# A change to a kernel

A Trainium2 kernel in raw Bass. Each change is traced through the code before it is run; then its result is given, and at the end why.

## The inputs

From the reference program:

~~~python
D_MODEL = 2048
BATCH = 1
SEQ = 1024
DEPTH = 1
DEC_BATCH = 1
DEC_SEQ = 64
PAST_LEN = 128
CHUNK = 64
D_SSM = D_MODEL // 2
D_ATT = D_MODEL // 2
D_INNER = D_SSM + D_ATT
SSM_GROUP = 16
N_GROUPS = D_SSM // SSM_GROUP
STATE_DIM = 64
HEAD_DIM = 128
N_HEADS = D_ATT // HEAD_DIM
Q_BLOCK = 128
D_PROJ = 2 * D_SSM + 4 * D_ATT + N_HEADS
EPS = 1e-6
F_BIAS_INIT = 3.0
DT_MIN = 0.001
DT_MAX = 0.1
kernel_name = "hymba_s5_fox_streaming_encoder"
~~~

The reference program's inputs, by name, type and shape:

~~~text
x_prompt: float32 [1, 1024, 2048]
x_sample: float32 [1, 64, 2048]
cache_k: float32 [1, 1, 128, 8, 128]
cache_v: float32 [1, 1, 128, 8, 128]
cache_logf: float32 [1, 1, 128, 8]
state_ssm_re: float32 [1, 1, 64, 64]
state_ssm_im: float32 [1, 1, 64, 64]
norm_gain: float32 [1, 2048]
w_in: float32 [1, 2048, 6152]
b_f: float32 [1, 8]
q_norm_gain: float32 [1, 128]
k_norm_gain: float32 [1, 128]
ssm_log_dt: float32 [1, 64]
ssm_a_re: float32 [1, 64, 64]
ssm_a_im: float32 [1, 64, 64]
ssm_b_re: float32 [1, 64, 64, 16]
ssm_b_im: float32 [1, 64, 64, 16]
ssm_c_re: float32 [1, 64, 16, 64]
ssm_c_im: float32 [1, 64, 16, 64]
ssm_d: float32 [1, 64, 16]
w_glu: float32 [1, 1024, 1024]
b_glu: float32 [1, 1024]
ssm_out_norm: float32 [1, 1024]
att_out_norm: float32 [1, 1024]
w_out: float32 [1, 2048, 2048]
~~~

## The kernel

This version passes the check below. Parts that the changes do not touch are left out, as marked.

~~~python
import math
from contextlib import ExitStack
import concourse.bass as bass
import concourse.mybir as mybir
D_MODEL, SEQ, DEC, PAST = 2048, 1024, 64, 128
D_SSM = D_ATT = 1024
NH, HD = 8, 128
NG, GC, NP = 64, 16, 64
D_PROJ = 2 * D_SSM + 4 * D_ATT + NH
EPS = 1e-6
P = 128
TOK = SEQ + DEC
KT = D_MODEL // P
TT = SEQ // P + 1
# ... lines 15 to 24 left out
CT = SEQ + PAST + DEC
# ... lines 26 to 31 left out
def build_kernel(nc, x_prompt, x_sample, cache_k, cache_v, cache_logf, state_ssm_re, state_ssm_im,
# ... lines 33 to 37 left out
    f32, r32, bf16, i32 = mybir.dt.float32, mybir.dt.float32r, mybir.dt.bfloat16, mybir.dt.int32
    ALU, ACT, AX = mybir.AluOpType, mybir.ActivationFunctionType, mybir.AxisListType
    ds = bass.ds
    V, S, G, T = nc.vector, nc.scalar, nc.gpsimd, nc.tensor
# ... lines 42 to 54 left out
    def pool_of(stack):
        def sb(name, shape, dt=f32):
            return stack.enter_context(nc.sbuf_tensor(name, shape, dt))
# ... lines 58 to 77 left out
    zg_s = scratch("zg_s", [D_SSM, TOK])
    zs_s = scratch("zs_s", [D_SSM, TOK])
    ya_s = scratch("ya_s", [D_ATT, TOK])
    ys_s = scratch("ys_s", [D_SSM, TOK])
    nc_s = scratch("nc_s", [NH, SEQ + PAST + DEC])
    w_in_v = w_in[0].rearrange("(k p) n -> p k n", p=P)
    w_glu_v = w_glu[0].rearrange("(k p) n -> p k n", p=P)
    w_out_v = w_out[0].rearrange("(k p) n -> p k n", p=P)
    with ctx:
        sb = pool_of(ctx)
        ident = sb("ident", [P, P])
        identb = sb("identb", [P, P], bf16)
        maskb = sb("maskb", [P, P], bf16)
        ones = sb("ones", [P, P])
        delta = sb("delta", [P, GC])
        vec = sb("vec", [P, 34])
        epsc = sb("epsc", [P, 1])
        tabs = sb("tabs", [P, 1])
        wraw = sb("wraw", [P, RAW, PIECE, P])
        whi = sb("whi", [P, SPL, PIECE, P], r32)
        wlo = sb("wlo", [P, SPL, PIECE, P], r32)
        GB = ctx.enter_context(nc.psum_tensor("GB", [P, 3 * 512], f32))
        TB = ctx.enter_context(nc.psum_tensor("TB", [P, 5 * 512], f32))
# ... lines 101 to 107 left out
        class Weights:
# ... lines 109 to 118 left out
            def split_hi(self, m, s, loads):
                S.wait_ge(self.w_in[s % RAW], 16 * loads)
                S.wait_ge(self.mm, m + 1)
                S.copy(whi[:, s % SPL], wraw[:, s % RAW]).then_inc(self.hi, 1)
            def split_lo(self, m, s):
                V.wait_ge(self.hi, m + 1)
                V.tensor_tensor(wlo[:, s % SPL], wraw[:, s % RAW], whi[:, s % SPL].bitcast(f32),
                                ALU.subtract).then_inc(self.lo, 1)
# ... lines 127 to 148 left out
        with ExitStack() as st:
# ... lines 150 to 193 left out
            with nc.Block() as block:
                @block.sync
                def _(sp):
# ... lines 197 to 232 left out
                    sp.dma_start(logf_sample[0, 0], lt[0:DEC, TT - 1]).then_inc(e["out"], 16)
# ... lines 234 to 254 left out
                def _(act):
                    act.wait_ge(ident_done, 2)
                    o = Order(act, "act_order")
                    def x_square(m):
# ... lines 259 to 267 left out
                        S.activation(ssq[0:n, m, 2:3], ssq[0:n, m, 0:1], ACT.Sqrt).then_inc(sqrt_done, 1)
# ... lines 269 to 341 left out
                def _(dve):
# ... lines 343 to 360 left out
                    def x_rest(m):
                        n = rows[m]
                        for b in range(4):
                            dve.wait_ge(x_hi, 4 * m + b + 1)
                            tb = TB[:, b * 512:(b + 1) * 512].rearrange("p (k t) -> p k t", k=4)[:, :, 0:n]
                            V.tensor_tensor(XL[:, 4 * b:4 * b + 4, m * P:m * P + n], tb,
                                            XH[:, 4 * b:4 * b + 4, m * P:m * P + n].bitcast(f32),
                                            ALU.subtract).then_inc(x_lo, 1)
# ... lines 369 to 516 left out
        with ExitStack() as st:
# ... lines 518 to 565 left out
            with nc.Block() as block:
# ... lines 567 to 702 left out
                def _(dve):
# ... lines 704 to 736 left out
                    def take_u(tile):
                        dve.wait_ge(W.done[1], tile + 1)
                        V.tensor_copy(cols(UZ, 1), group(GB, 1)).then_inc(e["gd"], 1)
                    th = lambda i: TR[:, i].rearrange("p a b -> p (a b)")
                    tr = lambda i: th(i).unsqueeze(1).to_broadcast([P, 2, 4 * SC])
                    def body(j, at, last):
                        for s in range(HP if last else 0, NPC):
# ... lines 744 to 770 left out
                            if s == at["s"]:
# ... lines 772 to 777 left out
                                V.tensor_tensor(SS[:, 0], M1[:, 0], M2[:, 1], ALU.subtract).then_inc(e["g_done"], 1)
# ... lines 779 to 788 left out
                            if s == at["h"]:
# ... lines 790 to 794 left out
                                V.tensor_tensor(H[NP:P, 0::2, 1:HC], h4(SS, 1, 0), h4(M2, 0, 0), ALU.subtract).then_inc(e["h_dve"], 1)
# ... lines 796 to 892 left out
                def _(pe):
                    pe.wait_ge(e["zero_done"], 3)
                    W.credit("pe")
                    def body(j, at, last):
                        for s in range(HP if last else 0, NPC):
# ... lines 898 to 905 left out
                            if s == 0 or (last and s == HP):
                                def free(b):
                                    pe.wait_ge(e["ga"], 5 * j + 1 + b)
                                    if b == 1:
                                        pe.wait_ge(e["gd"], j + 1)
                            elif s == HP:
                                def free(b):
                                    if b == 1:
                                        pe.wait_ge(e["gd"], j + 2)
                                    else:
                                        pe.wait_ge(e["ga"], 5 * j + 4 + b // 2)
                            k = PIECE * (s % HP)
                            W.multiply(number(j, s), s, k, k == 0, k == KT - PIECE, free=free)
                            if s == at["st1"]:
                                pe.wait_ge(e["ls_act"], j + 1)
                                pe.wait_ge(e["ls_dve"], j + 1)
                                pe.wait_ge(e["ga"], 5 * j + 3)
                                pe.wait_ge(e["gd"], j + 1)
# ... lines 924 to 979 left out
                                                      ident[0:NBS, 0:NBS])
                                ins.then_inc(e["z_mm"], 1)
                                pe.wait_ge(e["fb_ready"], j + 1)
                                T.transpose(TB[0:16, 4 * 512:4 * 512 + P], FB[:], ident[:]).then_inc(e["fin_mm"], 1)
                    for s in range(HP):
                        W.multiply(s, s, PIECE * s, s == 0, s == HP - 1)
                    with pe.Fori(0, NJ - 1) as j:
# ... lines 987 to 996 stand in the diff
            NCB = sbp("NCB", [P, CT])
            PR = sbp("PR", [P, SEQ])
            PT = sbp("PT", [P, SEQ])
            CK, CV, KPT = sbp("CK", [PAST, P]), sbp("CV", [PAST, P]), sbp("KPT", [P, PAST])
            qg = sbp("qg", [P, 1])
            mx, nmx, rsum, rrec = (sbp(n, [P, 1]) for n in ("mx", "nmx", "rsum", "rrec"))
            W = Weights("att", w_in_v, XH, XL)
            NPC = 4 * KT // PIECE
# ... lines 1005 to 1011 stand in the diff
            ZH, ZL = XH[:, 0:KG], XL[:, 0:KG]
            YH, YL = XH, XL
# ... lines 1014 to 1020 stand in the diff
            XO = (VT, KO)
            NCH = D_MODEL // P
            HPC = KG // PIECE
            NPO = 2 * HPC
            GLU0 = NH * NPC
            OUT0 = GLU0 + KG * GP
            zin = [sem(f"att_zin{k}") for k in range(KG)]
            yain = [sem(f"att_yain{k}") for k in range(KG - 1)]
            ysin = [sem(f"att_ysin{k}") for k in range(KG - 1)]
            onames = ("yahi", "yalo", "yshi", "yslo", "ss", "ms", "rt", "rr", "dg", "bc_mm", "bc", "ea", "es", "ot", "t_mm", "add",
# ... lines 1031 to 1036 left out
            def raw(slot):
# ... lines 1038 to 1043 left out
            SQ_AT = {8: (0, QR), 19: (1, KR)}
            SS_AT = {9: (0, 4), 20: (1, 7)}
# ... lines 1046 to 1049 left out
            RW = TOK // REC
# ... lines 1051 to 1054 left out
            def keys(i):
                return (P * (i + 1), P) if i < NR - 1 else (PAST + DEC, DEC)
            def row_at(s, at):
                return ROWS[at.index(s)], at.index(s)
            with nc.Block() as block:
                @block.sync
                def _(sp):
# ... lines 1062 to 1067 left out
                    def load_z(k):
                        sp.wait_ge(W.mm, W.multiplied(GLU0 - NPC // 4 + k // PIECE))
                        sp.dma_start(raw(XL[:, k]), zg_s[k * P:(k + 1) * P, :]).then_inc(zin[k], 16)
                    def load_ya(k):
                        sp.wait_ge(W.mm, W.multiplied(GLU0 - NPC // 4 + (KG + k) // PIECE))
                        sp.wait_ge(e["y_out"], 16 * (k + 1))
                        sp.dma_start(raw(XL[:, KG + k]), ya_s[k * P:(k + 1) * P, :]).then_inc(yain[k], 16)
                    def load_ys(k):
                        sp.wait_ge(W.mm, W.multiplied(OUT0 - GP + k // PIECE))
                        sp.wait_ge(e["ys_out"], 16 * (k + 1))
                        sp.dma_start(raw(XL[:, k]), ys_s[k * P:(k + 1) * P, :]).then_inc(ysin[k], 16)
# ... lines 1079 to 1097 left out
                def _(pool):
                    G.memset(SQA[:], 0.0).then_inc(e["init"], 1)
                    pool.wait_ge(e["init"], 1)
                    def part(h, gemm, att, ha):
                        if att:
                            pool.wait_ge(e["y"], NR * (ha + 1))
                            stand(pool, "pool")
                            if gemm:
                                pool.dma_start(ya_s[ds(ha * P, P), :], ZR[:]).then_inc(e["y_out"], 16)
                            pool.wait_ge(e["ysq"], ha + 1)
                            G.tensor_tensor(SQA[:], SQA[:], (SQ if gemm else QG)[:], ALU.add).then_inc(e["sqa"], 1)
                            pool.wait_ge(e["sqa"], ha + 1)
                        if gemm:
                            pool.wait_ge(e["qn_r"], h + 1)
                            if att:
                                pool.wait_ge(e["s_mm"], NR * (ha + 1))
                            stand(pool, "pool")
                            G.tensor_copy(QN[:], QR[:]).then_inc(e["qn"], 1)
                            if att:
                                pool.wait_ge(e["o_mm"], NR * (ha + 1))
                                pool.wait_ge(e["nmx"], NR * (ha + 1))
# ... lines 1119 to 1121 left out
                            pool.dma_start(NCB[:], nc_s[ds(h, 1), :].to_broadcast([P, CT])).then_inc(e["in"], 16)
                            for n, src, po, so in (("v", VT, v_prompt, v_sample), ("k", KO, k_prompt, k_sample)):
# ... lines 1124 to 1128 left out
                                pool.dma_start(so[0, 0].rearrange("p h d -> p (h d)")[:, ds(h * P, P)],
                                               src[0:DEC, TT - 1]).then_inc(e[n + "_out"], 16)
# ... lines 1131 to 1133 left out
                    def finish_glu(n):
                        pool.wait_ge(e["yg"], n + 1)
                        if n < KG - 1:
                            pool.dma_start(ys_s[n * P:(n + 1) * P, :], SG[:]).then_inc(e["ys_out"], 16)
                        pool.wait_ge(e["sqg"], n + 1)
                        if n:
                            G.tensor_tensor(SQS[:], SQS[:], QG[:], ALU.add).then_inc(e["sqs"], 1)
                        else:
                            G.tensor_copy(SQS[:], QG[:]).then_inc(e["sqs"], 1)
                        pool.wait_ge(e["sqs"], n + 1)
                    for n in range(KG):
                        if n == 0:
                            pool.wait_ge(e["v_mm"], NH)
                            pool.wait_ge(e["k_out"], 32 * NH)
                        else:
                            pool.wait_ge(e["yg"], n)
                        pool.dma_start(ZG[:], zg_s[n * P:(n + 1) * P, :]).then_inc(e["zs_in"], 16)
                        pool.dma_start(ZS, zs_s[n * P:(n + 1) * P, :]).then_inc(e["zs_in"], 16)
# ... lines 1152 to 1154 left out
                    pool.wait_ge(e["v_out"], 32 * NH)
                    def residual(n, b, turn):
# ... lines 1157 to 1161 left out
                        pool.dma_start(XO[b][0:DEC, TT - 1], x_sample[0][:, ds(n * P, P)]).then_inc(f[f"x_in{b}"], 16)
# ... lines 1163 to 1166 left out
                    def store(n, b):
# ... lines 1168 to 1171 left out
                        pool.dma_start(y_sample[0][:, ds(n * P, P)], XO[b][0:DEC, TT - 1]).then_inc(f[f"o_out{b}"], 16)
                    residual(0, 0, None)
                    finish_glu(KG - 1)
                    pool.wait_ge(e["k_out"], 32 * NH)
# ... lines 1176 to 1179 left out
                            store(2 * i + b, b)
                            residual(2 * i + b + 2, b, i + 1)
                            join(2 * i + b + 1, 1 - b)
                    store(NCH - 2, 0)
                    join(NCH - 1, 1)
                    store(NCH - 1, 1)
                    for b in range(2):
# ... lines 1187 to 1192 stand in the diff
                    def table(func):
                        o.then(S.activation(tabs[:], epsc[:], func))
                    def square_glu(n):
                        act.wait_ge(e["yg"], n + 1)
                        if n:
                            act.wait_ge(e["sqs"], n)
                        if n == KG - 1:
                            act.wait_ge(e["sqa"], NH)
                        S.activation(QG[:], SG[:], ACT.Square).then_inc(e["sqg"], 1)
                    def split_z(k):
                        act.wait_ge(zin[k], 16)
                        S.copy(ZH[:, k], raw(XL[:, k])).then_inc(e["zhi"], 1)
                    def split_ya(k):
                        if k < KG - 1:
                            act.wait_ge(yain[k], 16)
                            S.activation(YH[:, KG + k], raw(XL[:, KG + k]), ACT.Copy, scale=vec[:, 24 + k:25 + k]).then_inc(f["yahi"], 1)
                        else:
                            act.wait_ge(e["y"], NR * NH)
                            S.activation(YH[:, KG + k], ZR[:], ACT.Copy, scale=vec[:, 24 + k:25 + k]).then_inc(f["yahi"], 1)
                    def split_ys(k):
                        if k < KG - 1:
                            act.wait_ge(ysin[k], 16)
                            S.activation(YH[:, k], raw(XL[:, k]), ACT.Copy, scale=vec[:, 16 + k:17 + k]).then_inc(f["yshi"], 1)
                        else:
                            act.wait_ge(e["yg"], KG)
                            act.wait_ge(W.mm, W.multiplied(OUT0 - 1))
                            S.activation(YH[:, k], SG[:], ACT.Copy, scale=vec[:, 16 + k:17 + k]).then_inc(f["yshi"], 1)
                    def part(h, gemm, att, ha):
                        last = isinstance(h, int) and h == NH - 1
                        for s in range(NPC):
# ... lines 1223 to 1225 left out
                            if not gemm and s in YA_AT:
                                split_ya(YA_AT[s])
                            if not gemm and s % GP == GP - 1:
                                n = s // GP
                                if n:
                                    act.wait_ge(e["ys_out"], 16 * n)
                                for b in range(3):
# ... lines 1233 to 1236 left out
                                    S.activation(cols(SG, b), group(GB, b), ACT.Sigmoid, bias=vec[:, 8 + n:9 + n]
                                                 ).then_inc(e["sig"], 1)
                                table(ACT.Exp)
                            if gemm and s in (7, 15, 23):
                                raw = {7: QR, 15: KR, 23: VR}[s]
                                if s == 7 and att:
                                    act.wait_ge(e["qn"], h)
                                act.wait_ge(W.done[0], 4 * h + s // 8 + 1)
                                S.copy(cols(raw, 0), group(GB, 0)).then_inc(e["ga"], 1)
                                act.wait_ge(W.mm, W.multiplied(h * NPC + s))
                                S.copy(cols(raw, 2), group(GB, 2)).then_inc(e["ga"], 1)
                            if gemm and s == NPC - 1:
                                if att:
                                    act.wait_ge(e["y_out"], 16 * h)
                                for b in range(3):
# ... lines 1252 to 1255 left out
                                    S.activation(cols(ZR, b), group(GB, b), ACT.Silu).then_inc(e["ga"], 1)
                            if gemm:
                                m = s + SPL
                                W.split_hi(h * NPC + m, m, h * (NPC // RAW) + m // RAW + 1)
                            else:
                                m = NH * NPC + s + SPL
                                W.split_hi(m, m, m // RAW + 1)
                            if gemm and s in RT_AT:
                                w = RT_AT[s]
# ... lines 1265 to 1271 stand in the diff
                                i, p = row_at(s, S_AT)
                                w, n = keys(i)
                                act.wait_ge(e["nmx"], NR * ha + p + 1)
                                S.activation(PR[0:n, 0:w], PR[0:n, 0:w], ACT.Exp, bias=nmx[0:n],
                                             accum_out=rsum[0:n]).then_inc(e["exp"], 1)
                            if att and s == KPT_AT:
                                act.wait_ge(e["kpt_mm"], ha + 1)
                                S.copy(KPT[:], TB[:, 1024:1024 + PAST]).then_inc(e["kpt"], 1)
                            if att and s in T_AT:
                                i, p = row_at(s, T_AT)
                                act.wait_ge(e["pt_mm"], NR * ha + p + 1)
                                if i < NR - 1:
                                    b = min(i + 1, 4) * P
                                    S.copy(PT[:, 0:b], TB[:, 1024:1024 + b]).then_inc(e["pt_act"], 1)
                                else:
                                    S.copy(PT[:, 0:DEC], TB[:, 1024:1024 + DEC])
                                    S.copy(PT[0:DEC, P:P + DEC], TB[0:DEC, 1024 + P:1024 + P + DEC]).then_inc(e["pt_act"], 1)
                            if gemm and s in SQ_AT:
                                w, raw = SQ_AT[s]
# ... lines 1291 to 1301 stand in the diff
                                    act.wait_ge(e["kn"], h + 1)
                                else:
                                    act.wait_ge(e["sqs"], KG - 1)
                                S.activation((SQ if gemm else QG)[:], ZR[:], ACT.Square).then_inc(e["ysq"], 1)
                            if gemm and s == KT_AT:
                                act.wait_ge(e["k_mm"], h + 1)
                                act.wait_ge(e["k_out"], 32 * h)
                                S.copy(KO[:, 0:4], TB[:, 0:512].rearrange("p (m d) -> p m d", m=4))
                                S.copy(KO[0:DEC, TT - 1], TB[0:DEC, 4 * 512:4 * 512 + P]).then_inc(e["k_act"], 1)
                            if not gemm and s % GP == GP - 2:
                                table(ACT.Sigmoid)
                            if not gemm and s % GP == 0 and s:
                                square_glu(s // GP - 1)
                            if gemm and s == NPC - 2:
                                table(ACT.Silu)
                            if gemm and s == VT_AT:
                                act.wait_ge(e["v_mm"], h + 1)
                                act.wait_ge(e["v_out"], 32 * h)
                                S.copy(VT[:, 0:4], TB[:, 1024:1536].rearrange("p (m d) -> p m d", m=4))
                                S.copy(VT[0:DEC, TT - 1], TB[0:DEC, 4 * 512:4 * 512 + P]).then_inc(e["v_act"], 1)
# ... lines 1322 to 1329 left out
                    def root(w):
                        act.wait_ge(f["ms"], 2 - w)
                        S.activation(rm[:, 1, w, 0:TT - 1], rm[:, 0, w, 0:TT - 1], ACT.Sqrt)
                        S.activation(rm[0:DEC, 1, w, TT - 1:TT], rm[0:DEC, 0, w, TT - 1:TT], ACT.Sqrt).then_inc(f["rt"], 1)
                    def spread(w):
                        act.wait_ge(f["bc_mm"], 2 - w)
                        for b in range(3):
                            S.copy(cols(RB[w], b), group((GB, TB)[w], b)).then_inc(f["bc"], 1)
# ... lines 1338 to 1357 left out
                def _(dve):
                    V.tensor_scalar(qg[:], vec[:, 32:33], HD ** -0.5, None, ALU.mult).then_inc(e["qg"], 1)
                    dve.sem_inc(W.lo, RAW)
                    dve.wait_ge(e["qg"], 1)
# ... lines 1362 to 1364 left out
                    def gate_glu(n):
                        dve.wait_ge(e["sig"], 3 * n + 3)
                        dve.wait_ge(e["zs_in"], 32 * (n + 1))
                        V.tensor_tensor(SG[:], SG[:], ZG[:], ALU.mult).then_inc(e["y1"], 1)
                        dve.wait_ge(e["y1"], n + 1)
                        V.tensor_tensor(SG[:], SG[:], ZS, ALU.mult).then_inc(e["yg"], 1)
                    def rest_z(k):
                        dve.wait_ge(e["zhi"], k + 1)
                        V.tensor_tensor(ZL[:, k], raw(XL[:, k]), ZH[:, k].bitcast(f32), ALU.subtract).then_inc(e["zlo"], 1)
                    def rest_ya(k):
                        dve.wait_ge(f["yahi"], k + 1)
                        V.scalar_tensor_tensor(YL[:, KG + k], raw(XL[:, KG + k]) if k < KG - 1 else ZR[:], vec[:, 24 + k:25 + k],
                                               YH[:, KG + k].bitcast(f32), ALU.mult, ALU.subtract).then_inc(f["yalo"], 1)
                    def rest_ys(k):
                        dve.wait_ge(f["yshi"], k + 1)
                        V.scalar_tensor_tensor(YL[:, k], raw(XL[:, k]) if k < KG - 1 else SG[:], vec[:, 16 + k:17 + k],
                                               YH[:, k].bitcast(f32), ALU.mult, ALU.subtract).then_inc(f["yslo"], 1)
                    def part(h, gemm, att, ha):
                        last = isinstance(h, int) and h == NH - 1
                        for s in range(NPC):
# ... lines 1385 to 1387 left out
                            if not gemm and s in YA_AT:
                                rest_ya(YA_AT[s])
                            if gemm and s in (7, 15, 23):
                                dve.wait_ge(W.done[1], 4 * h + s // 8 + 1)
                                raw = {7: QR, 15: KR, 23: VR}[s]
                                if s == 7 and att:
                                    dve.wait_ge(e["qn"], h)
                                V.tensor_copy(cols(raw, 1), group(GB, 1)).then_inc(e["gd"], 1)
                            if gemm:
# ... lines 1397 to 1400 left out
                            if not gemm and s % GP == 0 and s:
                                gate_glu(s // GP - 1)
                            if att and s in O_AT:
                                i, p = row_at(s, O_AT)
                                n = keys(i)[1]
                                dve.wait_ge(e["o_mm"], NR * ha + p + 1)
                                V.tensor_tensor(ZR[:, i * P:i * P + n], TB[:, 4 * 512:4 * 512 + n], ZR[:, i * P:i * P + n],
                                                ALU.mult).then_inc(e["y"], 1)
                            if att and s in S_AT:
                                i, p = row_at(s, S_AT)
                                w, n = keys(i)
                                c = 0 if i < NR - 1 else SEQ
                                if p == 0:
                                    dve.wait_ge(e["in"], 48 * (ha + 1))
                                dve.wait_ge(e["s_mm"], NR * ha + p + 1)
                                stand(dve, "dve")
                                o.then(V.tensor_tensor_reduce(out=PR[0:n, 0:w], in0=TB[0:n, 0:w], in1=NCB[0:n, c:c + w], scale=1.0,
                                                              scalar=-3e38, op0=ALU.add, op1=ALU.max, accum_out=mx[0:n]))
                                V.tensor_scalar(nmx[0:n], mx[0:n], -1.0, None, ALU.mult).then_inc(e["nmx"], 1)
                                dve.wait_ge(e["exp"], NR * ha + p + 1)
                                o.then(V.reciprocal(rrec[0:n], rsum[0:n]))
                                V.tensor_scalar(PR[0:n, 0:w], PR[0:n, 0:w], rrec[0:n], None, ALU.mult).then_inc(e["pn"], 1)
                            if att and s in T_AT and 4 <= row_at(s, T_AT)[0] < NR - 1:
# ... lines 1424 to 1429 stand in the diff
                                        if x == 0:
                                            dve.wait_ge(e["rt"], 2 * h + w + 1)
                                        a = SQ[:, RW * x:RW * (x + 1)]
                                        o.then(V.reciprocal(a, a))
                            if gemm and s == QN_AT:
                                V.scalar_tensor_tensor(QR[:], QR[:], qg[:], SQ[:], ALU.mult, ALU.mult).then_inc(e["qn_r"], 1)
                            if gemm and s == KN_AT:
                                V.scalar_tensor_tensor(KN[:], KR[:], vec[:, 33:34], SQ[:], ALU.mult, ALU.mult).then_inc(e["kn"], 1)
                            if gemm and s == KT_AT:
                                dve.wait_ge(e["k_mm"], h + 1)
                                dve.wait_ge(e["k_out"], 32 * h)
                                V.tensor_copy(KO[:, 4:8], TB[:, 512:1024].rearrange("p (m d) -> p m d", m=4)).then_inc(e["k_dve"], 1)
                            if gemm and s == VT_AT:
                                dve.wait_ge(e["v_mm"], h + 1)
                                dve.wait_ge(e["v_out"], 32 * h)
                                V.tensor_copy(VT[:, 4:8], TB[:, 1536:2048].rearrange("p (m d) -> p m d", m=4)).then_inc(e["v_dve"], 1)
                    part(0, True, False, None)
                    with dve.Fori(1, NH - 1) as h:
                        o.enter(h - 1, 2 * NR + 2 * REC)
# ... lines 1449 to 1452 left out
                    def scales(w):
                        dve.wait_ge(f["ss"], 2 - w)
                        sums = TB[:, 4 * 512 + TT * w:4 * 512 + TT * (w + 1)]
                        tiles = ((slice(0, P), slice(0, TT - 1)), (slice(0, DEC), slice(TT - 1, TT)))
                        ms, rt, rr, tmp = (lambda p, m, i=i: rm[p, i, w, m] for i in range(4))
# ... lines 1458 to 1461 left out
                        for p, m in tiles:
                            o.then(V.reciprocal(rr(p, m), rt(p, m)))
                            o.then(V.tensor_tensor(tmp(p, m), rr(p, m), rr(p, m), ALU.mult))
                            o.then(V.scalar_tensor_tensor(tmp(p, m), tmp(p, m), -0.5, ms(p, m), ALU.mult, ALU.mult))
                            o.then(V.scalar_tensor_tensor(rr(p, m), tmp(p, m), 1.5, rr(p, m), ALU.add, ALU.mult))
# ... lines 1467 to 1519 left out
                def _(pe):
                    W.credit("pe")
                    def part(h, gemm, att, ha):
                        for s in range(NPC):
                            if gemm:
                                def free(b):
                                    if s == 0:
                                        if att:
                                            pe.wait_ge(e["ga"], 9 * h - 2 + b)
                                    elif b == 1:
                                        pe.wait_ge(e["gd"], 3 * h + s // 8)
                                    else:
                                        pe.wait_ge(e["ga"], 9 * h + s // 4 - (b == 0))
                                k = PIECE * (s % 8)
                                W.multiply(h * NPC + s, s, k, k == 0, k == KT - PIECE, free=free if k == 0 else None)
                            else:
                                def free(b):
                                    if s == 0:
                                        pe.wait_ge(e["ga"], 9 * NH - 2 + b)
                                    else:
                                        pe.wait_ge(e["sig"], s // GP * 3 - 2 + b)
                                if s < GP:
                                    pe.wait_ge(e["zlo"], PIECE * (s + 1))
                                W.multiply(GLU0 + s, s, PIECE * (s % GP), s % GP == 0, s % GP == GP - 1, ZH, ZL,
# ... lines 1544 to 1549 stand in the diff
                                pe.wait_ge(e["pt_act"], NR * ha + p + 1)
                                if 4 <= i < NR - 1:
                                    pe.wait_ge(e["pt_dve"], 4 * ha + i - 3)
                                if p:
                                    pe.wait_ge(e["y"], NR * ha + p)
                                O = TB[:, 4 * 512:4 * 512 + n]
                                if i < NR - 1:
                                    for b in range(i + 1):
                                        ins = T.matmul(O, VT[:, b], PT[:, b * P:(b + 1) * P], start=b == 0, stop=b == i)
                                else:
                                    T.matmul(O, CV[:], PT[:, 0:DEC], start=True, stop=False)
                                    ins = T.matmul(O, VT[0:DEC, TT - 1], PT[0:DEC, P:P + DEC], start=False, stop=True)
                                ins.then_inc(e["o_mm"], 1)
                            if att and s in S_AT:
                                i, p = row_at(s, S_AT)
                                w, n = keys(i)
                                if p == 0:
                                    pe.wait_ge(e["qn"], ha + 1)
                                    pe.wait_ge(e["kn"], ha + 1)
                                    pe.wait_ge(e["k_act"], ha + 1)
                                    pe.wait_ge(e["k_dve"], ha + 1)
                                    pe.wait_ge(e["v_act"], ha + 1)
                                    pe.wait_ge(e["v_dve"], ha + 1)
                                else:
                                    pe.wait_ge(e["nmx"], NR * ha + p)
                                if i < NR - 1:
# ... lines 1576 to 1580 left out
                                else:
                                    pe.wait_ge(e["kpt"], ha + 1)
                                    q = QN[:, SEQ:TOK]
                                    T.matmul(TB[0:DEC, 0:PAST], q, KPT[:], start=True, stop=True)
                                    T.matmul(TB[0:DEC, PAST:w], q, KN[:, SEQ:TOK], start=True, stop=False)
                                    ins = T.matmul(TB[0:DEC, PAST:w], identb[0:DEC, 0:DEC], maskb[0:DEC, 0:DEC],
                                                   start=False, stop=True)
                                ins.then_inc(e["s_mm"], 1)
                            if att and s == KPT_AT:
                                pe.wait_ge(e["in"], 48 * (ha + 1))
                                pe.wait_ge(e["pt_act"], NR * ha + sum(t < s for t in T_AT))
                                T.transpose(TB[:, 1024:1024 + PAST], CK[:], ident[:]).then_inc(e["kpt_mm"], 1)
                            if att and s in T_AT:
                                i, p = row_at(s, T_AT)
                                w, n = keys(i)
                                pe.wait_ge(e["pn"], NR * ha + p + 1)
                                if s > KPT_AT:
                                    pe.wait_ge(e["kpt"], ha + 1)
                                if p:
                                    pe.wait_ge(e["pt_act"], NR * ha + p)
                                if i < NR - 1:
                                    for b in range(i + 1):
                                        ins = T.transpose(TB[:, 1024 + b * P:1024 + (b + 1) * P], PR[:, b * P:(b + 1) * P], ident[:])
                                else:
                                    stand(pe, "pe")
# ... lines 1606 to 1620 stand in the diff
                                    pe.wait_ge(e["kn"], h + 1)
                                    if att:
                                        pe.wait_ge(e["y"], NR * (ha + 1))
                                else:
                                    pe.wait_ge(e["ga"], 9 * h + 6)
                                    pe.wait_ge(e["gd"], 3 * h + 3)
                                    pe.wait_ge(e["k_act"], h + 1)
                                for m in range(TT):
                                    n = min(P, TOK - m * P)
# ... lines 1630 to 1636 left out
                    def sums(w):
                        if w:
                            pe.wait_ge(e["sqa"], NH)
                            pe.wait_ge(e["y"], NR * NH)
                        else:
                            pe.wait_ge(e["sqs"], KG)
                        for m in range(TT):
                            n = min(P, TOK - m * P)
                            ins = T.matmul(TB[0:n, 4 * 512 + TT * w + m:4 * 512 + TT * w + m + 1], RB[w][:, m * P:m * P + n],
                                           ones[:, 0:1], start=True, stop=True)
                        ins.then_inc(f["ss"], 1)
                    def broadcast(w):
# ... lines 1649 to 1652 left out
                        for b, (c, n) in enumerate(COLS):
                            full = min(n, SEQ - c)
                            ins = T.matmul(bank[:, 512 * b:512 * b + full], ones[:], DG[w][:, c:c + full], start=True, stop=True)
                            if full < n:
                                ins = T.matmul(bank[:, 512 * b + full:512 * b + n], ones[0:DEC], DG[w][0:DEC, SEQ:],
# ... lines 1658 to 1669 left out
                    def out_chunk(n, b):
                        first = isinstance(n, int) and n == 0
                        for s in range(NPO):
                            free = None
                            if s == 0:
                                def free(i):
                                    if first:
                                        pe.wait_ge(e["sig"], 3 * KG - 2 + i)
# ... lines 1678 to 1680 left out
                            elif s == HPC:
                                def free(i):
                                    if first:
                                        pe.wait_ge(f["bc"], 3)
                                        pe.wait_ge(e["y"], NR * NH)
# ... lines 1686 to 1733 left out
~~~

## The check

Each version is built for the chip and then run in the instruction-level simulator with its race detector on. The run must end, and the outputs must be finite and agree with the reference within bounds. A version can fail by a data race, a semaphore race, a deadlock, NaN or inf, wrong values, a read of memory that it has not written, or a refusal by the build. The simulator fills memory that was never written with NaN and refuses most reads of bytes that still belong to an earlier tile.

## Change 1, to the kernel above

~~~diff
--- before.py
+++ after.py
@@ -987,10 +987,16 @@
                         body(j, FULL, False)
                     body(NJ - 1, LAST, True)
         free_semaphores()
+        with ExitStack() as st:
+            SQL = st.enter_context(nc.sbuf_tensor("SQL", [P, TOK], r32))
         SQ, SQA = sb("SQ", [P, TOK]), sb("SQA", [P, TOK])
         with ExitStack() as st:
             sbp = pool_of(st)
-            QR, KR, VR, ZR = (sbp(n, [P, TOK]) for n in ("QR", "KR", "VR", "ZR"))
+            QR, KR = (sbp(n, [P, TOK]) for n in ("QR", "KR"))
+            with ExitStack() as over:
+                SQH = over.enter_context(nc.sbuf_tensor("SQH", [P, TOK], r32))
+            VR, ZR = (sbp(n, [P, TOK]) for n in ("VR", "ZR"))
+            onesr = sbp("onesr", [P, P], r32)
             QN, KN = sbp("QN", [P, TOK]), sbp("KN", [P, TOK])
             VT = sbp("VT", [P, TT, P])
             KO = sbp("KO", [P, TT, P])
@@ -1005,7 +1011,7 @@
             NR = 9
             names = ("ga", "gd", "sq", "ss_mm", "rt", "qn_r", "qn", "kn", "kpt_mm", "kpt", "s_mm", "nmx", "exp", "pn",
                      "pt_mm", "pt_act", "pt_dve", "o_mm", "y", "v_mm", "v_act", "v_dve", "k_mm", "k_act", "k_dve",
-                     "in", "zhi", "zlo", "zs_in", "sig", "y1", "yg", "sqg", "sqs", "ys_out", "k_out", "v_out", "y_out", "ysq", "sqa", "init", "qg", "rr")
+                     "in", "zhi", "zlo", "zs_in", "sig", "y1", "yg", "sqg", "sqs", "ys_out", "k_out", "v_out", "y_out", "ysq", "sqa", "init", "qg", "rr", "sqf", "sql", "or")
             e = {n: sem("att_" + n) for n in names}
             KG = D_SSM // P
             GP = KG // PIECE
@@ -1014,7 +1020,7 @@
             SG, QG, ZG, ZS = QR, KR, VR, KO[:].rearrange("p m d -> p (m d)")[:, 0:TOK]
             SQS = SQ
             RB = (SQS, SQA)
-            rm = sbp("rm", [P, 4, 2, TT])
+            rm = NCB[:, 0:8 * TT].rearrange("p (i w m) -> p i w m", i=4, w=2)
             DG = (QN, KN)
             OT = (VR, KR)
             TM = ZR
@@ -1187,6 +1193,7 @@
                         pool.wait_ge(f[f"o_out{b}"], 32 * (NCH // 2))
                 @block.scalar
                 def _(act):
+                    S.copy(onesr[:], ones[:]).then_inc(e["or"], 1)
                     for s in range(SPL):
                         W.split_hi(s, s, 1)
                     o = Order(act, "act_tables")
@@ -1265,7 +1272,7 @@
                                 table(ACT.Sqrt)
                                 act.wait_ge(e["ss_mm"], 2 * h + w + 1)
                                 S.activation(SQ[:, 0:SEQ], TB[:, 0:SEQ], ACT.Sqrt, bias=epsc[:], scale=1.0 / HD)
-                                S.activation(SQ[:, SEQ:TOK], TB[:, 4 * 512 + P:4 * 512 + P + DEC], ACT.Sqrt, bias=epsc[:],
+                                S.activation(SQ[:, SEQ:TOK], TB[:, 3 * 512:3 * 512 + DEC], ACT.Sqrt, bias=epsc[:],
                                              scale=1.0 / HD).then_inc(e["rt"], 1)
                                 table(ACT.Exp)
                             if att and s in S_AT:
@@ -1291,11 +1298,10 @@
                                 act.wait_ge(e["ga"], 9 * h + 2 * w + 2)
                                 act.wait_ge(e["gd"], 3 * h + w + 1)
                                 if w:
-                                    act.wait_ge(e["qn_r"], h + 1)
+                                    act.wait_ge(e["ss_mm"], 2 * h + 1)
                                 elif att:
-                                    act.wait_ge(e["kn"], h)
-                                    act.wait_ge(e["sqa"], ha)
-                                S.activation(SQ[:], raw[:], ACT.Square).then_inc(e["sq"], 1)
+                                    act.wait_ge(e["v_mm"], h)
+                                S.activation(SQH[:], raw[:], ACT.Square).then_inc(e["sq"], 1)
                             if att and s == YSQ_AT:
                                 act.wait_ge(e["y"], NR * (ha + 1))
                                 if gemm:
@@ -1424,6 +1430,19 @@
                                 i, p = row_at(s, T_AT)
                                 dve.wait_ge(e["pt_mm"], NR * ha + p + 1)
                                 V.tensor_copy(PT[:, 512:P * (i + 1)], TB[:, 1536:1024 + P * (i + 1)]).then_inc(e["pt_dve"], 1)
+                            if gemm and s in SQ_AT:
+                                w, raw = SQ_AT[s]
+                                dve.wait_ge(e["ga"], 9 * h + 2 * w + 2)
+                                dve.wait_ge(e["gd"], 3 * h + w + 1)
+                                if w:
+                                    dve.wait_ge(e["qn_r"], h + 1)
+                                elif att:
+                                    dve.wait_ge(e["kn"], h)
+                                    dve.wait_ge(e["sqa"], ha)
+                                V.tensor_tensor(SQ[:], raw[:], raw[:], ALU.mult).then_inc(e["sqf"], 1)
+                                dve.wait_ge(e["sq"], 2 * h + w + 1)
+                                dve.wait_ge(e["sqf"], 2 * h + w + 1)
+                                V.tensor_tensor(SQL[:], SQ[:], SQH[:].bitcast(f32), ALU.subtract).then_inc(e["sql"], 1)
                             for w in range(2):
                                 for x, at in enumerate(REC_AT[w]):
                                     if gemm and at == s:
@@ -1544,6 +1563,16 @@
                                            free=free if s % GP == 0 else None)
                             if gemm and s - 1 in RT_AT:
                                 pe.wait_ge(e["rt"], 2 * h + RT_AT[s - 1] + 1)
+                            if gemm and s in SS_AT:
+                                w, p = SS_AT[s]
+                                pe.wait_ge(e["or"], 1)
+                                pe.wait_ge(e["sql"], 2 * h + w + 1)
+                                if att:
+                                    pe.wait_ge(e["nmx"], NR * ha + p)
+                                for c, d, n in ((0, 0, 512), (512, 512, 512), (SEQ, 3 * 512, DEC)):
+                                    T.matmul(TB[:, d:d + n], onesr[:], SQH[:, c:c + n], start=True, stop=False)
+                                    ins = T.matmul(TB[:, d:d + n], onesr[:], SQL[:, c:c + n], start=False, stop=True)
+                                ins.then_inc(e["ss_mm"], 1)
                             if att and s in O_AT:
                                 i, p = row_at(s, O_AT)
                                 w, n = keys(i)
@@ -1606,15 +1635,6 @@
                                     T.transpose(TB[:, 1024:1024 + DEC], PR[0:DEC, 0:PAST], ident[0:DEC, 0:DEC])
                                     ins = T.transpose(TB[0:DEC, 1024 + P:1024 + P + DEC], PR[0:DEC, PAST:w], ident[0:DEC, 0:DEC])
                                 ins.then_inc(e["pt_mm"], 1)
-                            if gemm and s in SS_AT:
-                                w, p = SS_AT[s]
-                                pe.wait_ge(e["sq"], 2 * h + w + 1)
-                                if att:
-                                    pe.wait_ge(e["nmx"], NR * ha + p)
-                                    pe.wait_ge(e["y"], NR * ha + p)
-                                for c, d, n in ((0, 0, 512), (512, 512, 512), (SEQ, 4 * 512 + P, DEC)):
-                                    ins = T.matmul(TB[:, d:d + n], ones[:], SQ[:, c:c + n], start=True, stop=True)
-                                ins.then_inc(e["ss_mm"], 1)
                             if gemm and s in (KT_AT, VT_AT):
                                 src, base, name = (KN, 0, "k") if s == KT_AT else (VR, 1024, "v")
                                 if s == KT_AT:
~~~

### Trace

1. The diff, hunk by hunk.
- Hunk 1: `SQL` (r32, [P, TOK]) is allocated and freed at once, then `SQ`, `SQA`. `SQH` (r32) is allocated and freed between `KR` and `VR`. `onesr` (r32, [P, P]) is new.
- Hunk 2: new semaphores `sqf`, `sql`, `or`.
- Hunk 3: `rm` becomes a view of `NCB[:, 0:72]`.
- Hunk 4: ScalarE copies `ones` into `onesr` and increments `or`.
- Hunk 5: the Sqrt of the DEC tail reads `TB` at column 1536 (TB bank 3) instead of 2176 (TB bank 4).
- Hunk 6: Square now writes `SQH`. The waits on `qn_r`, `kn`, `sqa` give way to `ss_mm`, `v_mm`.
- Hunk 7: VectorE writes `SQ` = raw·raw, then `SQL` = `SQ` − `SQH`.
- Hunks 8 and 9: the sum matmuls move ahead of the `O_AT` block, run as hi/lo pairs in r32, and write TB banks 0, 1, 3. The waits on `sq` and `y` go; waits on `or` and `sql` come.

2. Aliasing. A tensor freed on exit leaves its bytes to the next allocation. `SQL` is meant to lie on `SQ`, and `SQH` on `VR`, each 1088 × 4 = 4352 bytes a partition. The allocator's placement is not printed, so both readings are traced. With aliasing, growth is 512 bytes for `onesr` less 288 for `rm`, too small to sum.

3. Reads under a changed name. `SQH` is written by Square before VectorE (`sq` ≥ 2h+w+1) and TensorE (through `sql`) read it. `SQL` is written by the subtract before `pe.wait_ge(e["sql"], ...)`. `SQ` is rewritten in full by the two Sqrt lines (0:SEQ and SEQ:TOK) before the reciprocals read it. `VR` is rewritten at s=23 by `cols(raw, 0)`, `cols(raw, 1)` and `cols(raw, 2)` before the V transposes read it. Every name has its own writer first, so no read falls on an earlier tile's bytes.

4. Does `SQH` overwrite a live `VR`? At s=8 of head h, the last reader of `VR` is the V transpose of head h−1, which increments `v_mm` to h. `act.wait_ge(e["v_mm"], h)` covers it: head 1 waits 1, head 6 waits 6, head 7 waits 7. Head 0 has no earlier reader in this phase. At s=19 the last readers of `SQH` are the w=0 sum matmuls, and `ss_mm` ≥ 2h+1 (1, 3, … 15) covers them. VectorE's read of `SQH` precedes `sql`, which precedes those matmuls.

5. Does the s=23 write of `VR` race the w=1 matmuls at s=20? ScalarE waits `W.done[0]` ≥ 4h+3 and VectorE waits `W.done[1]` ≥ 4h+3. Both come from the multiply at s=23, issued after s=20. The Trainium skill, "TensorE: Matmul & The Clock Gate", states that matmuls start and end in program order. That order closes the question.

6. The VectorE write of `SQ`, and so of `SQL`'s bytes.
- w=0, head h ≥ 1: readers were the `KN` scaling (`kn` ≥ h) and the GpSimd add into `SQA` (`sqa` ≥ ha). Both waits moved here verbatim from ScalarE. The w=1 matmuls of head h−1 precede `rt`, then the reciprocals, then `kn`.
- w=1: `qn_r` ≥ h+1 follows the reciprocals, which follow `rt` ≥ 2h+1, which follows `ss_mm` ≥ 2h+1.
- The subtract waits on its own engine's `sqf` ≥ 2h+w+1, so the read after write is guarded by a semaphore. `tensor_tensor` has no two-port mode, and an exact in-place overlap is elementwise.
- The Sqrt into `SQ` waits `ss_mm` ≥ 2h+w+1, after the last read of `SQL`.
- `raw` is read after `ga` ≥ 9h+2w+2 and `gd` ≥ 3h+w+1, the counts ScalarE uses. `QR` is scaled in place at `QN_AT` only after `rt`, downstream of both squares.

7. TB banks 0 and 1. The wait `nmx` ≥ 9·ha+p is kept. Writes to these banks are unchanged in range, and the block moved earlier only past `O_AT`, `S_AT`, `KPT_AT` and `T_AT` of the same s. If `S_AT` held 9 or 20 at a position of `p` or later, the old order would have overwritten fresh scores, so it does not. The wait after the sums, `rt` at s−1 in `RT_AT`, stands before the new block and is unchanged.

8. TB bank 3, columns 1536 to 1599, is the new target. Its other users in `part` are:
- the `T_AT` transposes for b ≥ 4, at columns 1024+512 upward, read by VectorE with `pt_dve`;
- the V transposes, read by `VT[:, 4:8]` with `v_dve`.

Does the sum land between a transpose and its copy? The `y` wait that guarded bank 4 is gone, and no `pt_dve` wait was added. An `O_AT` block issued at an earlier s waits `pt_dve` ≥ 4·ha+i−3, which orders that row's copy ahead of any later matmul. Since the block now precedes `O_AT` of the same s, a row with 4 ≤ i ≤ 7 transposed at s=8 or 19 with its `O_AT` at 9 or 20 would be exposed on the TensorE side.

9. The VectorE side of the same question. In VectorE's program order the `pt_dve` copy at step s comes directly before the new `SQ_AT` block. TensorE waits `sql` ≥ 2h+w+1, incremented by the subtract at s=8 or 19. Every bank 3 copy for T steps ≤ 8 (or ≤ 19) was issued earlier on VectorE, with the multiply and the `sqf` wait between. The skill page "PSUM — Partial Sum Buffer" calls that queue strict FIFO, and `sqf` makes the subtract start only after the multiply completed. A T step at s=9 or 20 itself would transpose after the sum, perhaps before Sqrt has read bank 3. The old code had that same exposure for bank 4 against `O_AT`. `T_AT`, `O_AT`, `RT_AT` and `ROWS` are left out; the printed lines show no such collision. `v_dve` ≥ ha+1 is waited at p=0 of `S_AT`, ahead of rows 4 and 7.

10. Operands. ScalarE and VectorE already write r32 in `whi` and `wlo` with the same `bitcast(f32)` form. Both matmul operands are r32 with 128 columns stationary, moving sizes 512, 512 and 64, and each output lies in one bank. Each pair has `start=True` then `start=False` on its own bank, so the written-bits give hi + lo. `or` reaches 1 once and is waited at 1.

11. `rm` on `NCB`. 8·9 = 72 ≤ CT = 1216. The last reader of `NCB` is the final head's `tensor_tensor_reduce`. `scales(1)` waits `ss`, and `sums(1)` waits `y` ≥ 72, downstream of every `nmx`. The last `NCB` DMA was waited through `in` ≥ 48·8. `scales(0)` comes later by its count of 2. Only written parts `tiles` are read in the printed lines.

12. Deadlock. ScalarE at s=8 waits on TensorE of head h−1; VectorE waits `sq` from ScalarE's s=8; TensorE at s=9 waits `sql`. ScalarE's `split_hi` for step 8 precedes its Square, and every wait points backward. No cycle forms.

13. Weighing. No printed line gives a certain fault. The riskiest new access is the sum's write to TB bank 3, closed by `pe.wait_ge(e["sql"], 2 * h + w + 1)` for earlier copies and by the `rt` wait for later transposes, subject to schedule tables that are left out. A bank 3 race is possible, not shown. The forecast is a pass.

Verdict before the run: it passes the check (chance of passing: 66 in 100).

### Result

The version passed the check. It also gave the right result on a Trainium2 chip.

## Why change 1 passed

A near version read memory that it had not written, or went out of bounds:

~~~text
RuntimeError: Attempt to read data for sbuf tensor ones (id: 10) accessed memory that's potentially conflicting with
  - onesr (line 92, 
~~~

From that version to this one:

~~~diff
--- before.py
+++ after.py
@@ -89,6 +89,4 @@
         identb = sb("identb", [P, P], bf16)
         maskb = sb("maskb", [P, P], bf16)
-        with ExitStack() as over:
-            onesr = over.enter_context(nc.sbuf_tensor("onesr", [P, P], r32))
         ones = sb("ones", [P, P])
         delta = sb("delta", [P, GC])
@@ -999,4 +997,5 @@
                 SQH = over.enter_context(nc.sbuf_tensor("SQH", [P, TOK], r32))
             VR, ZR = (sbp(n, [P, TOK]) for n in ("VR", "ZR"))
+            onesr = sbp("onesr", [P, P], r32)
             QN, KN = sbp("QN", [P, TOK]), sbp("KN", [P, TOK])
             VT = sbp("VT", [P, TT, P])
@@ -1022,5 +1021,5 @@
             SQS = SQ
             RB = (SQS, SQA)
-            rm = sbp("rm", [P, 4, 2, TT])
+            rm = NCB[:, 0:8 * TT].rearrange("p (i w m) -> p i w m", i=4, w=2)
             DG = (QN, KN)
             OT = (VR, KR)
~~~

The change holds because each tensor laid over another's bytes is written under its own name before it is read under that name. `S.activation(SQH[:], raw[:], ACT.Square)` and the subtract into `SQL` precede the matmuls through `pe.wait_ge(e["sql"], 2 * h + w + 1)`. The two Sqrt lines (1024 + 64 = 1088 columns) give `SQ` back, and the s=23 copies give `VR` back.

`onesr` cannot be treated this way. The near version allocated and freed it just before `ones = sb("ones", [P, P])`, both 512 bytes a partition, so `ones` took its bytes. `S.copy(onesr[:], ones[:])` then hands those bytes to `onesr`, and no printed line rewrites `ones`. The message names the pair: a read of `ones` conflicting with `onesr`. It does not name the instruction: likely `ones[:, 0:1]` in `sums`. The rule is the simulator's refusal to read bytes that belong to another tensor; it comes from the message. In the original kernel no printed line lays another tensor over the bytes of `ones`.

`onesr = sbp("onesr", [P, P], r32)` gives it separate space. The `rm` lines of that diff touch neither name in the message. If `ones` holds 1.0, as its name suggests (its fill is not printed), the bytes would hold 1.0 under either name, so harm on a chip is unlikely (not run).

The trace in hindsight. Step 3 decided it, with the waits of steps 4 to 6; it applied the rule that refused the near version but did not list `onesr`, which only steps 1 and 2 name, as a new allocation. One sentence of step 9 is false: the old code did not have "that same exposure" for bank 4. The old tail sums stood in columns 2176 to 2239 and the `O_AT` output in columns 2048 to 2175 at most, so they shared a bank, but the old sums came after the `O_AT` block of the same s, and the `rt` wait stood before the next `O_AT` block. A `T_AT` transpose with b = 4 starts at column 1536, on the new sums themselves. Step 2 rested on unprinted placement and, though it says that both readings are traced, sized only the shared one; the near message shows that a freed tensor's bytes pass to the next one. Steps 5, 7, 9 and 11 rested on left-out lines (`W.done`, `S_AT`, `T_AT`, `RT_AT`, `ROWS`). The pass settles the bank 3 doubt for the simulated schedule, and the chip run gave the right result.

To carry over. When an r32 tensor is laid over an f32 tensor's bytes by allocating and freeing it, list every later read of each name and find the write under that same name that comes after the other name's last write before that read. A constant written once, before the other name's write, such as `ones`, has no such write, so the simulator refuses most later reads of it.
